# A change to a kernel

A Trainium2 kernel in raw Bass. Each change is traced through the code before it is run; then its result is given, and at the end why.

## The inputs

From the reference program:

~~~python
D_MODEL = 1024
BATCH = 1
SEQ = 512
DEPTH = 1
CHUNK = 64
QBLK = 128
MEM_LEN = 256
EPS = 1e-6
POOL_WIDTH = D_MODEL // 4
POOL_GROUPS = 4
POOL_GDIM = POOL_WIDTH // POOL_GROUPS
POOL_WINDOWS = (2, 4, 8, 16)
RWKV_WIDTH = D_MODEL // 4
RWKV_HEAD = 64
RWKV_HEADS = RWKV_WIDTH // RWKV_HEAD
D_DECAY_LORA = 64
D_AAA_LORA = 64
D_GATE_LORA = 128
RWKV_COLS = 3 * RWKV_WIDTH + D_DECAY_LORA + D_AAA_LORA + D_GATE_LORA
RWKV_SPLITS = tuple(int(i) for i in np.cumsum(
    [RWKV_WIDTH, RWKV_WIDTH, RWKV_WIDTH, D_DECAY_LORA, D_AAA_LORA]))
RWKV_GN_EPS = 64e-5
DIFF_WIDTH = D_MODEL // 2
DIFF_HEADS = 4
DIFF_VDIM = DIFF_WIDTH // DIFF_HEADS
DIFF_QK = DIFF_VDIM // 2
DIFF_COLS = 3 * DIFF_WIDTH
P_IN = POOL_WIDTH + RWKV_COLS + DIFF_COLS
XA_HEADS = 4
XA_HEAD = D_MODEL // XA_HEADS
D_FF = 2816
CONV_W = 3
F32 = jnp.float32
SGU_CHUNK = 128
SGU_GROUPS = 4
SGU_GROUP_DIM = 128
SGU_WIDTH = SGU_GROUPS * SGU_GROUP_DIM
N_HEADS = 8
HEAD_DIM = 64
IDX_HEADS = 8
IDX_DIM = 64
def setup_inputs(seed=0):
    out = dict(first_inputs(seed))
    for name, value in second_inputs(seed + 1).items():
        if name != "x":
            out[name + "_2"] = value
    for name, value in third_inputs(seed + 2).items():
        if name != "x":
            out[name + "_3"] = value
    return out
def setup_inputs(seed=0):
    import zlib
    import numpy as np
    out = dict(_drawn_inputs(seed))
    spreads = {}
    factors = {'xa_norm_g': 4.752, 'mem_norm_g': 3.297, 'xa_q_norm': 3.771, 'xa_k_norm': 4.059}
    for name, (base, spread) in spreads.items():
        noise = np.random.default_rng([zlib.crc32(name.encode()), seed]).standard_normal(out[name].shape)
        drawn = base * np.exp(spread * noise) if base else spread * noise
        out[name] = __import__('jax').numpy.asarray(drawn.astype(out[name].dtype))
    for name, factor in factors.items():
        out[name] = (out[name] * factor).astype(out[name].dtype)
    return out
~~~

## The kernel

This version passes the check below. Parts that the changes do not touch are left out, as marked.

~~~python
from contextlib import ExitStack, contextmanager
import math
import numpy as np
import concourse.bass as bass
from concourse import mybir
F32 = mybir.dt.float32
F32R = mybir.dt.float32r
ALU = mybir.AluOpType
ACT = mybir.ActivationFunctionType
AX = mybir.AxisListType.X
P = 128
D = 1024
KT = D // P
S = 512
# ... lines 15 to 20 left out
CH = 64
NCH = S // CH
HD = 64
# ... lines 24 to 45 left out
for _n, _c in [("mix_norm_g", KT), ("pool_scale", 2), ("rwkv_mu", 8), ("rwkv_w0", 2), ("rwkv_a0", 2),
               ("rwkv_k_k", 2), ("rwkv_k_a", 2), ("rwkv_r_k", 2), ("rwkv_ln_w", 2), ("rwkv_ln_b", 2),
               ("diff_q_norm", 1), ("diff_k_norm", 1), ("diff_subln", 1), ("xa_norm_g", KT),
               ("mem_norm_g", KT), ("xa_q_norm", 2), ("xa_k_norm", 2), ("ffn_norm_g", KT),
               ("ffn_conv_w", 3 * FT), ("ffn_conv_b", FT),
               ("norm1_g_2", KT), ("norm2_g_2", KT), ("norm_f_g_2", KT),
               ("fgt_bias_3", 1), ("gdn_a_log_3", 1), ("gdn_dt_bias_3", 1), ("gdn_conv_w_3", 4 * 12),
               ("gdn_norm_w_3", 1), ("gate_bias_3", 16), ("norm_mix_w_3", KT), ("norm_ffn_w_3", KT),
# ... lines 54 to 60 stand in the diff
    ident = np.eye(P)
    ones = np.ones((P, P))
    blk = (i[:, None] // HD == i[None, :] // HD) * 1.0
    half = HD // 2
    rot = np.zeros((P, P))
    for p in range(P):
        if p % HD < half:
            rot[p + half, p] = -1.0
        else:
            rot[p - half, p] = 1.0
    upper = (i[:, None] <= i[None, :]) * 1.0
    sq = np.concatenate([ident, ones, blk, rot, upper], axis=1)
    def level(n, l):
        a = np.arange(n)
# ... lines 75 to 83 stand in the diff
        lg[:C3, l] = level(C3, l)
    lg[:C3, LEVELS_G] = level(C3, 0).T
    lg[:C3, LEVELS_G + 1] = np.eye(C3)
    lg[:C3, LEVELS_G + 2] = c[:, None] > c[None, :]
    lg[:C3, LEVELS_G + 3] = c[:, None] < c[None, :]
    lg[:C3, LEVELS_G + 4] = c[:, None] <= c[None, :]
# ... lines 90 to 92 left out
    chunk_keep = np.broadcast_to((t % CH != 0) * 1.0, (P, S))
# ... lines 94 to 98 left out
    inv = np.float32(10000.0) ** (-np.arange(0, HD, 2, dtype=np.float32) / np.float32(HD))
    ang = (pos[None, :] * inv[:, None]).astype(np.float32)
# ... lines 101 to 104 left out
    parts = {"c_square": sq, "c_levels_r": lr, "c_levels_g": lg, "c_recip_count": recip_count,
# ... lines 106 to 108 left out
class Slabs:
    def __init__(self, nc, ctx, stream, total):
# ... lines 111 to 116 left out
        self.hi_ready, self.lo_ready, self.used = (ctx.enter_context(nc.semaphore(f"slabs_{n}"))
# ... lines 118 to 142 left out
        at = slice(j * D // of, (j + 1) * D // of)
# ... lines 144 to 150 left out
        at = slice(j * D // of, (j + 1) * D // of)
# ... lines 152 to 176 left out
    def __init__(self, K, ctx, steps, rows, shape, norm=None, parts=ROW_PARTS, at=None, split=0):
        self.parts, self.split = parts, split
        self.norm, self.tiles = norm, shape[0] if len(shape) > 1 else 1
        self.nc, self.slabs, self.rows, self.steps, self.n0 = K.nc, K.slabs, rows, steps, K.slabs.n
# ... lines 181 to 236 left out
    nc.tensor.matmul(to, lhsT[0], rhs[0], start=start, stop=False)
    nc.tensor.matmul(to, lhsT[0], rhs[1], start=False, stop=False)
    return nc.tensor.matmul(to, lhsT[1], rhs[0], start=False, stop=stop)
def warm(K, bank, count, cols=512):
    for _ in range(count):
        K.nc.tensor.matmul(K.ps[:, bank, 0:cols], K.ident, K.sq[:, 0:cols], start=True, stop=True)
class Chain:
    def __init__(self, eng, sem):
        self.eng, self.sem, self.n = eng, sem, 0
# ... lines 246 to 249 left out
class Core:
    def __init__(self, nc, ctx, stream, total):
        self.nc, self.ctx = nc, ctx
        self.ps = ctx.enter_context(nc.psum_tensor("ps", [P, 8, 512], F32))
# ... lines 254 to 258 left out
        self.xn = ctx.enter_context(nc.sbuf_tensor("xn", [P, KT, T3], F32))
        self.eps = ctx.enter_context(nc.sbuf_tensor("eps", [P, 7], F32))
        self.ident, self.ones, self.blk, self.rot, self.upper = (self.sq[:, n * P:(n + 1) * P] for n in range(5))
# ... lines 262 to 267 left out
    def sem(self, name):
        self.count += 1
        self.in_use.append(self.nc.alloc_semaphore(name=f"{name}_{self.count}"))
        return self.in_use[-1]
# ... lines 272 to 286 left out
    def pick(self, h, n, rows=8):
        return self.ident[0:rows, h:h + 1].to_broadcast((rows, n))
    def buf(self, ctx, name, shape, dtype=F32):
        self.count += 1
        return ctx.enter_context(self.nc.sbuf_tensor(f"{name}_{self.count}", shape, dtype))
# ... lines 292 to 300 left out
        both = ctx.enter_context(self.nc.sbuf_tensor(f"{name}_{self.count}", [P, skipped // 4 + 2 * words], F32R))
# ... lines 302 to 306 left out
    rows = space[:, 0:math.prod(shape[:-1]) * pitch].rearrange("p (r n) -> p r n", n=pitch)[:, :, 0:shape[-1]]
# ... lines 308 to 312 left out
    arrived, set_up = K.sem("inputs_arrived"), K.sem("eps_set")
# ... lines 314 to 335 left out
    def __init__(self, K, ctx, src, dst, gain, cols, arrived=None):
        self.arrived = arrived
        self.K, self.src, self.dst, self.gain, (self.lo, self.hi) = K, src, dst, gain, cols
        self.n = self.hi - self.lo
        self.tiles = [(a, min(a + P, self.n)) for a in range(0, self.n, P)]
# ... lines 341 to 347 left out
        K, nc = self.K, self.K.nc
# ... lines 349 to 353 left out
        for rows, a, b in self.lots:
            nc.scalar.activation(self.rstd[0:rows, a:b], K.ps[0:rows, 3 + a:3 + b, 0], ACT.Sqrt, bias=K.eps_col[0:rows, :], scale=1.0 / D).then_inc(self.rooted, 1)
    def tensor(self, pe):
        K, nc = self.K, self.K.nc
# ... lines 358 to 367 left out
        K, nc = self.K, self.K.nc
# ... lines 369 to 384 left out
def norm_stage(K, src, dst, gain, cols, transfers=None):
# ... lines 386 to 403 left out
def residual_norm(K, ctx, gain, cols, arrived=None):
    return Norm(K, ctx, lambda k: K.h[:, k, :], lambda k: K.xn[:, k, :], gain, cols, arrived)
class Group:
    def __init__(self, feed, banks, first, steps, filled, filled_before=0, joint=False):
        self.feed, self.banks, self.first, self.steps, self.filled, self.joint = feed, banks, first, steps, filled, joint
        self.before = filled_before
# ... lines 410 to 416 left out
    def products(self, pe, product, drained=None):
# ... lines 418 to 442 left out
    def __init__(self, K, ctx, gain, n, scale=None, known=False, arrived=None, src=None, like=None, apart=False, at=OPERAND_AT):
        self.K, self.n, self.arrived, self.bias = K, n, arrived, K.eps_col
# ... lines 445 to 453 left out
        self.tiles = [(a, min(a + P, n)) for a in range(0, n, P)]
# ... lines 455 to 462 left out
        K = self.K
        self.gain, self.split, self.known, self.before = gain, split, known, None
# ... lines 465 to 468 left out
        self.split, self.before = True, before
# ... lines 470 to 479 left out
        self.K.nc.vector.scalar_tensor_tensor(out=self.lo[:, k], in0=self.shaped(self.src(k)), scalar=self.K.vec(self.gain, k),
                                              in1=self.hi[:, k].bitcast(F32), op0=ALU.mult, op1=ALU.subtract).then_inc(self.lo_ready, 1)
# ... lines 482 to 493 left out
        K = self.K
# ... lines 495 to 499 left out
        K = self.K
        act.wait_ge(self.summed, 1)
        for rows, a, b in self.lots:
# ... lines 503 to 505 left out
        for rows, a, b in self.lots:
            self.K.nc.vector.reciprocal(self.rstd[0:rows, a:b], self.rstd[0:rows, a:b]).then_inc(self.inverted, 1)
    def spreads(self, pe):
        K = self.K
# ... lines 510 to 515 left out
        K = self.K
# ... lines 517 to 528 left out
        self.K.nc.vector.scalar_tensor_tensor(out=self.lo[:, k, META:T3], in0=self.h[:, k, 0:S], scalar=self.gains.both[:, k:k + 1],
                                              in1=self.hi[:, k, META:T3].bitcast(F32), op0=ALU.mult, op1=ALU.subtract).then_inc(self.lo_ready, 1)
# ... lines 531 to 556 left out
        self.K, self.ins, self.meta = K, ins, K.xn[:, :, 0:META]
        self.both, self.weight = (K.buf(ctx, f"carried_{n}", [P, KT]) for n in ("gains", "weight"))
# ... lines 559 to 561 left out
        K, nc = self.K, self.K.nc
        last = K.vec_all("norm_f_g_2")
# ... lines 564 to 572 left out
        self.K, self.h, self.to, self.rows, self.factor = K, K.h, K.xn, rows, factor
# ... lines 574 to 623 left out
    def __init__(self, K, rows, name, tiles, banks, behind=0, early=False, first=0):
        self.K, self.nc, self.slabs, self.rows, self.tiles, self.count = K, K.nc, K.slabs, rows, tiles, tiles + behind
# ... lines 626 to 632 left out
        self.drained = K.sem(f"{name}_drained")
    def tile(self, i):
        c = len(self.halves)
        b = (self.first + c * i) % self.cut
        return self.K.ps[:, b:b + c, 0:self.n // c]
# ... lines 638 to 645 left out
    def product(self, pe, i, at=None, beside=None):
        slabs, rows, n = self.slabs, self.rows, self.n0 + i
        at = self.tile(i) if at is None else at
# ... lines 649 to 670 left out
    def token_major(self, pe, i, j, banks, filled, beside=None):
        n, last = self.n0 + i, KT // 2 - 1
# ... lines 673 to 685 left out
        rows, slabs = self.rows, self.slabs
# ... lines 687 to 707 left out
        rows, slabs = self.rows, self.slabs
# ... lines 709 to 728 left out
    def __init__(self, K, ctx, name, rows, ups, downs, parts=None):
# ... lines 730 to 733 left out
        self.hid_hi_ready, self.hid_lo_ready, self.filled = (K.sem(f"{name}_{x}") for x in ("hid_hi_ready", "hid_lo_ready", "filled"))
# ... lines 735 to 742 left out
        slabs, rows, nc = self.slabs, self.rows, self.nc
# ... lines 744 to 815 left out
        self.K, self.then = K, then
        self.filled, self.added = K.sem("out_filled"), K.sem("h_added")
# ... lines 818 to 839 left out
        K, feed, then = self.K, self.feed, self.then
# ... lines 841 to 850 left out
        self.K, self.minus_lambda, self.ins = K, minus_lambda, ins
# ... lines 852 to 854 left out
        self.prod = K.buf(ctx, "lambda_products", [P, HD])
        self.arrived, self.summed, self.exped = (K.sem(n) for n in ("lambda_arrived", "lambda_summed", "lambda_exped"))
# ... lines 857 to 871 left out
class Pool:
    STEPS = 10
    def __init__(self, K, w, pool_u, y, ins):
        self.K, self.u, self.y, self.ins, self.w = K, pool_u, y, ins, w
        spare = K.xn[:].rearrange("p k t -> p (k t)")
        wide, n = 4 * (16 + S), 2 * S
        self.sums = spare[:, 0:wide].rearrange("p (n t i) -> p n t i", n=2, t=2)
        self.recip, self.diff = (spare[:, wide + j * n:wide + (j + 1) * n].rearrange("p (t i) -> p t i", t=2) for j in range(2))
        self.arrived, self.chain = K.sem("pool_arrived"), K.sem("pool_chain")
    def start_product(self):
        self.filled = self.K.sem("pool_filled")
# ... lines 883 to 886 left out
        nc, sums, diff = self.K.nc, self.sums, self.diff
# ... lines 888 to 906 left out
        K = self.K
# ... lines 908 to 910 left out
        K = self.K
# ... lines 912 to 915 left out
def front_1_stage(K, y, pool_u, z, V, diff_qk, diff_v, dist, minus_lambda, pooled, ins):
    nc = K.nc
    POOL, QK, DV, TILES = 8, 10, 18, 22
    TANH, KK, RK, NORM = 5, 8, 12, 13
    (gate, a_t, b_t, k_t, r_t, bonus, p_end) = V
# ... lines 921 to 923 left out
    rk = logw
# ... lines 925 to 930 left out
    with ExitStack() as local:
# ... lines 932 to 946 left out
        with K.stage() as block:
# ... lines 948 to 965 left out
            def _(pe):
                for i in range(TILES):
# ... lines 968 to 997 left out
                    if i == RK:
                        for t in range(2):
                            pe.wait_ge(kk_root, t + 1)
                            pe.wait_ge(rk_ready, t + 1)
                            nc.tensor.matmul(K.ps[:, 6 + t, :], K.blk, rk[:, t, :], start=True, stop=True).then_inc(rk_sum, 1)
# ... lines 1003 to 1063 left out
            def _(dve):
# ... lines 1065 to 1073 left out
                for i in range(TILES):
# ... lines 1075 to 1119 left out
                    if i == KK + 5:
                        dve.wait_ge(decays, 2)
                        dve.wait_ge(b_ready, 1)
                        nc.vector.scalar_tensor_tensor(out=a_t[:], in0=kk[:], scalar=-1.0, in1=p_before, op0=ALU.mult, op1=ALU.mult)
                        nc.vector.tensor_copy(p_end[:], p_now[:].rearrange("p t (c i) -> p t c i", i=CH)[:, :, :, CH - 1]).then_inc(weighed, 1)
                        lam.vector(dve, link)
            @block.gpsimd
            def _(pool):
# ... lines 1128 to 1137 left out
                nc.gpsimd.tensor_tensor(b_t[:], kk[:], iclr[:], ALU.mult).then_inc(b_ready, 1)
# ... lines 1139 to 1141 left out
                pool.wait_ge(b_ready, 1)
                nc.gpsimd.tensor_tensor(b_t[:], b_t[:], p_inv, ALU.mult).then_inc(k_ready, 1)
# ... lines 1144 to 1161 left out
def token_tiles_stage(K, jobs, rows, tiles):
    nc = K.nc
    ready, drained = K.sem("turned"), K.sem("turned_out")
# ... lines 1165 to 1181 left out
BASE, SQUARE = 16, 32
class LowerBlocks:
# ... lines 1184 to 1191 left out
    def turned(self, g, n):
        return self.wide[g * SQUARE:(g + 1) * SQUARE, n].rearrange("p s (e u) -> p s e u", e=2)
    def side(self, e, rows):
        return self.sides[0:rows, e:e + 1]
    def take(self, link):
# ... lines 1197 to 1205 left out
        link(nc.vector.scalar_tensor_tensor(out=self.lower, in0=self.wide[:, :, :, 0:BASE], scalar=self.side(0, rows), in1=self.lower, op0=ALU.mult, op1=ALU.add))
    def solve(self, link):
        nc, inverse, lower = self.nc, self.inverse, self.lower
        shape = (self.groups * SQUARE, self.sets)
        for j in range(BASE - 1):
            columns, rows = j + 1, BASE - 1 - j
            product = self.part[:, :, 0:columns * rows].rearrange("p n (s r) -> p n s r", s=columns)
            at = inverse[:, :, 0:columns, j + 1:BASE]
            link(nc.vector.tensor_tensor(product, inverse[:, :, 0:columns, j:j + 1].to_broadcast((*shape, columns, rows)),
                                         lower[:, :, j:j + 1, j + 1:BASE].to_broadcast((*shape, columns, rows)), ALU.mult))
            link(nc.vector.tensor_tensor(at, at, product, ALU.add))
    def place(self, link, placed):
        nc, rows = self.nc, self.groups * SQUARE
        for e in range(2):
            link(nc.vector.tensor_scalar(self.wide[:, :, :, e * BASE:(e + 1) * BASE], self.inverse.rearrange("p n s r -> p n r s"), self.side(e, rows), None, ALU.mult))
        for n in range(self.sets):
            for g in range(self.groups):
                last = nc.vector.transpose(self.windows(self.invT, g, n), self.turned(g, n))
            last.then_inc(placed, 1)
    def clear(self, eng, cleared):
        eng.memset(self.inverse, 0.0).then_inc(cleared, 1)
    def unit_diagonal(self, eng, cleared):
        for n in range(self.sets):
            eng.memset(self.inverse[:, n].rearrange("p s r -> p (s r)")[:, 0:BASE * BASE:BASE + 1], 1.0).then_inc(cleared, 1)
def rwkv_chunk_stage(K, V, tok, out, ins):
    nc = K.nc
    (_, a_t, b_t, k_t, r_t, _, _) = V
# ... lines 1233 to 1301 stand in the diff
                    for c in range(NCH):
                        last = nc.tensor.matmul(pair(q, b)[:, c, :], tokens[:, q, c * CH:(c + 1) * CH], heads[:, q, c, :], start=True, stop=True)
                    last.then_inc(filled[q], 1)
                warm(K, 0, 4)
                for q in range(PAIRS):
                    pe.wait_ge(b_ready, 2 * (q + 1))
                    products(q, 0, a_t, b_blocks)
                for q in range(PAIRS):
                    pe.wait_ge(a_ready, 2 * (q + 1))
                    products(q, 2, k_t, a_blocks)
                for q in range(PAIRS):
                    pe.wait_ge(r_ready, 2 * (q + 1))
# ... lines 1314 to 1378 stand in the diff
                dve.wait_ge(unit_set, 2)
# ... lines 1380 to 1395 stand in the diff
                    act.wait_ge(zero, count)
# ... lines 1397 to 1425 stand in the diff
        self.K, self.mem, self.k, self.v, self.ins = K, mem, k, v, ins
        self.rows = Rows(K, ctx, "mem_norm_g", MEM, src=mem, arrived=[a for a in (K.sem("mem_arrived_first"), K.sem("mem_arrived_rest")) for _ in range(KT // 2)])
        self.n0 = K.slabs.n
        K.slabs.n += self.SLABS
        self.k_out, self.v_out, self.half_filled = K.sem("xa_k_out"), K.sem("xa_v_out"), K.sem("xa_v_filled")
    def sync(self, sp):
# ... lines 1432 to 1434 left out
    def bank(self, j):
        return 7 - j % 2
    def product(self, pe, j):
# ... lines 1438 to 1440 left out
        if j < KT:
# ... lines 1442 to 1445 left out
            for m in range(KT):
                if j == 0:
                    pe.wait_ge(rows.lo_ready, m + 1)
                mm = exact(nc, K.ps[:, self.bank(j), 0:MEM], cut(part, m * P, (m + 1) * P), (rows.hi[:, m], rows.lo[:, m]), m == 0, m == KT - 1)
        else:
            half, step = divmod(j - KT, 4)
            if step == 0:
                pe.wait_ge(self.v_out if half else self.k_out, 2 if half else KT)
# ... lines 1454 to 1461 left out
    def take_key(self, dve, j):
# ... lines 1463 to 1466 left out
        K.nc.vector.tensor_tensor(self.k[:, j, :], K.ps[:, self.bank(j), 0:MEM], self.rows.scale, ALU.mult).then_inc(self.k_out, 1)
    def take_values(self, act, half):
        K = self.K
        for t in range(2):
            if t:
                act.wait_ge(K.slabs.used, self.n0 + KT + 4 * half + 4)
            else:
                act.wait_ge(self.half_filled, half + 1)
            K.nc.scalar.activation(self.v[:, t, half * 512:(half + 1) * 512], K.ps[:, 6 + t, :], ACT.Copy, scale=self.rows.rstd[:, t:t + 1]).then_inc(self.v_out, 1)
def rwkv_scan_stage(K, V, tok, mats, y, memory):
# ... lines 1477 to 1481 left out
    with ExitStack() as local:
# ... lines 1483 to 1487 left out
        u_filled, u_ready, s_filled, s_ready, y_filled, y_out, chain, cleared = (K.sem(n) for n in (
# ... lines 1489 to 1491 left out
        half = [slice(o * HD, (o + 1) * HD) for o in range(2)]
# ... lines 1493 to 1498 left out
        with K.stage() as block:
# ... lines 1500 to 1503 left out
            def _(act):
                for c in range(NCH):
# ... lines 1506 to 1512 left out
                    nc.scalar.activation(yraw[:, :, c * CH:(c + 1) * CH], pairs(P, 4 + c % 2, CH), ACT.Copy).then_inc(y_out, 1)
# ... lines 1514 to 1530 left out
            def _(pe):
# ... lines 1532 to 1562 left out
                pe.wait_ge(y_out, NCH)
                pe.wait_ge(u_ready, NCH)
# ... lines 1565 to 1573 left out
            def _(dve):
# ... lines 1575 to 1577 left out
                for c in range(NCH):
                    dve.wait_ge(u_filled, c + 1)
                    grid = K.ps[0:CH, c % 2, 0:4 * HD].rearrange("p (h i) -> p h i", i=HD)
                    nc.vector.tensor_tensor(uv_tok[0:CH, c, :].rearrange("p (h i) -> p h i", i=HD), grid, x2[:, :, c, :], ALU.add).then_inc(u_ready, 1)
# ... lines 1582 to 1592 left out
                    for q in range(PAIRS):
                        for o in range(2):
                            nc.vector.scalar_tensor_tensor(out=state[half[o], (c + 1) % 2, q, half[o]], in0=pairs(P, 2 + c % 2, P)[half[o], q, half[o]],
                                                           scalar=p_end[half[o], q, c:c + 1], in1=kept[half[o], q, :], op0=ALU.mult, op1=ALU.add).then_inc(s_ready, 1)
# ... lines 1597 to 1642 left out
def head_norm_stage(K, groups, beside, jobs, tile_rows, tile_count):
# ... lines 1644 to 1654 left out
    with ExitStack() as local:
        square = K.buf(local, "head_square", [P, firsts[G], most])
        rstd = K.buf(local, "head_rstd", [P, G, 2 * ((most + P - 1) // P)])
        pair = K.buf(local, "head_rstd_rows", [P, 2, (most + P - 1) // P, 2, HD])
# ... lines 1659 to 1668 left out
        turned, even_out, odd_out = K.sem("tok_turned"), K.sem("tok_even_out"), K.sem("tok_odd_out")
# ... lines 1670 to 1675 left out
        def take(e, n):
            src, place, t0, k = lots[n]
            e.wait_ge(turned, n + 1)
# ... lines 1679 to 1686 left out
        with K.stage() as block:
# ... lines 1688 to 1736 left out
            def _(act):
                for at in range(0, firsts[G], 2):
                    nc.scalar.activation(square[:, at, 0:sources[at].shape[-1]], sources[at], ACT.Square).then_inc(squared, 1)
                def roots(n):
                    _, _, width, times = groups[n]
# ... lines 1742 to 1791 left out
def attention_stage(K, units, rows, scores, value, place, bias=None, diagonal=None, parts=1, minus_lambda=None, width=HD, value_rows=None, first=None, own=None, woven=None):
# ... lines 1793 to 1801 left out
    EXP, NORM, TURN, TURN_OUT, VALUE, OUT = 1, 2, 3, 4, 5, 6
    KEEP = TURN - EXP + 2
# ... lines 1804 to 1807 left out
    with ExitStack() as local:
# ... lines 1809 to 1813 left out
        padded, spread, scored, maxed, exped, inverted, p_ready, turned, pT_out, o_filled, o_out, chain = (K.sem(n) for n in (
            "att_padded", "factors_spread", "scored", "maxed", "exped", "inverted", "p_ready", "p_turned", "pT_out", "o_filled", "o_out", "att_chain"))
        def bank(u, part, n):
            lo = (u % 2) * 1024 + part * 512
            return flat[0:rows, lo:lo + n]
# ... lines 1819 to 1824 left out
        with K.stage() as block:
# ... lines 1826 to 1945 left out
            def _(pool):
                if value_rows > rows:
                    nc.gpsimd.memset(pT[HD:value_rows], 0.0).then_inc(padded, 1)
                for u in range(U):
# ... lines 1950 to 1952 left out
                    inv = stat[0:rows, u % KEEP, 0, 3:4]
# ... lines 1954 to 1957 left out
def mixer_1(K, y, ins):
    nc = K.nc
    with ExitStack() as mix:
        z = K.buf(mix, "rwkv_z", [P, 8, 1 + S])
        with ExitStack() as rec:
# ... lines 1963 to 1988 left out
            a_tok = K.buf(rec, "a_tok", [CH, NCH, 256])
# ... lines 1990 to 1994 left out
            spare = z[:].rearrange("p k t -> p (k t)")
            x1 = spare[:, 0:2 * S].rearrange("p (q c i) -> p q c i", q=2, c=NCH)
            x2 = spare[0:CH, 2 * S:6 * S].rearrange("p (h c i) -> p h c i", h=4, c=NCH)
# ... lines 1998 to 2007 left out
def cross_front_stage(K, rows, q, k, y):
# ... lines 2009 to 2012 left out
    place = {lane: n for n, lane in enumerate(line)}
    with ExitStack() as local:
# ... lines 2015 to 2021 left out
        def width(lane):
# ... lines 2023 to 2118 left out
def conv_ffn_1(K, rows, y, then):
    nc = K.nc
    with ExitStack() as local:
# ... lines 2122 to 2128 left out
        conv, gelu, chain, multiplied = (K.sem(n) for n in ("conv_done", "gelu_done", "conv_chain", "ffn_multiplied"))
# ... lines 2130 to 2242 left out
def front_2_stage(K, sgu, rows, u, vg, q, v, k, k_odd, qi, ki, wi, scores, spare, ins):
    nc = K.nc
    IDX, QI, VG, KK, QQ, UU, VV, SLABS = 0, 1, 5, 9, 13, 17, 21, 25
# ... lines 2246 to 2258 left out
    place = {lane: n for n, lane in enumerate(line)}
    table, part, relu = spare[:, 0:2, :], spare[:, 2:4, :], spare[:, 4:6, :]
    wide_w = spare[:, 6, :]
    with ExitStack() as local:
# ... lines 2263 to 2269 left out
        def bank(j):
            return j % 6
# ... lines 2272 to 2463 left out
def gates_select_stage(K, rows, gate, scores, mask, spare, ins):
# ... lines 2465 to 2467 left out
    with ExitStack() as local:
# ... lines 2469 to 2474 left out
        arrived, chain = K.sem("causal_arrived"), K.sem("select_chain")
# ... lines 2476 to 2528 left out
class WovenMerge:
# ... lines 2530 to 2562 left out
    def drain(self, dve, m):
        if m % 2:
            dve.wait_ge(self.K.slabs.used, self.n0 + m // 2 + 1)
        else:
            dve.wait_ge(self.filled, m // 2 + 1)
        self.K.nc.vector.tensor_tensor(self.merged(m), self.K.ps[:, self.BANKS[m % 2], :], self.gate(m), ALU.mult).then_inc(self.drained, 1)
# ... lines 2569 to 2585 left out
def merge_stage(K, yb, gate, merged):
    nc = K.nc
    filled, gated = K.sem("merge_filled"), K.sem("merge_gated")
# ... lines 2589 to 2670 left out
def block_2_mixer(K, rows, y, ins):
    with ExitStack() as mix:
# ... lines 2673 to 2678 left out
        with ExitStack() as att:
            mask = K.buf(att, "dsa_mask", [P, 4, S])
# ... lines 2681 to 2700 left out
QUAD = 4
# ... lines 2702 to 2759 left out
def mix_in_3_stage(K, network, fq, fk, fv, gin, wide_heads, causal, scale, factor, ins):
    nc = K.nc
    TILES, GDN, FV, FQ, FK = 25, 1, 13, 17, 21
    NORM, TURN, SUMS = 16, FV + 2, 6
# ... lines 2764 to 3085 left out
def gdn_rates_stage(K, wide_heads, q, q0, tok, last_decay, k_wide, zeroed, keys, values, rooms, gate_rows, ins):
# ... lines 3087 to 3092 left out
    with ExitStack() as local:
        turned, turned_out, spread, chain, q_filled, q_out, last_in, picked, cleared, tiles_turned, tiles_out = (K.sem(n) for n in (
            "rates_turned", "rates_out", "rates_spread", "rates_chain", "q_filled", "q_out", "last_in", "pair_picked", "k_tok_cleared", "tok_turned", "tok_out"))
        masks_in, hi_ready, lower_cleared = K.sem("gdn_masks_in"), K.sem("gate_rows_hi_ready"), K.sem("lower_rows_cleared")
# ... lines 3097 to 3100 left out
        def tile(n):
            return K.ps[0:C3, 4 + n % 4, :]
# ... lines 3103 to 3249 left out
    def drain(self, dve, half):
        i, c = divmod(half, 2)
        at = slice(c * TAIL // 2, (c + 1) * TAIL // 2)
        if c:
            dve.wait_ge(self.K.slabs.used, self.n0 + i + 1)
        else:
            dve.wait_ge(self.half_done, i + 1)
            if i == 0:
                dve.wait_ge(self.y_stored, 16)
            if i >= 4:
                dve.wait_ge(self.stored[i % 4], 16 * (i // 4))
        self.K.nc.vector.tensor_tensor(self.raw(i)[:, at], self.K.ps[:, self.BANKS[c], 0:TAIL // 2], self.rows.scale[:, at], ALU.mult).then_inc(self.drained, 1)
# ... lines 3262 to 3298 left out
        def mask(n):
            return masks_in[:, n:n + 1, :].to_broadcast(SH)
# ... lines 3301 to 3304 left out
        def bank(q, b, rows=C3, columns=C3):
            return K.ps[0:rows, 4 * q + b, 0:QUAD * C3].rearrange("p (h i) -> p h i", i=C3)[:, :, 0:columns]
# ... lines 3307 to 3945 left out
~~~

## The check

Each version is built for the chip and then run in the instruction-level simulator with its race detector on. The run must end, and the outputs must be finite and agree with the reference within bounds. A version can fail by a data race, a semaphore race, a deadlock, NaN or inf, wrong values, a read of memory that it has not written, or a refusal by the build. The simulator fills memory that was never written with NaN and refuses most reads of bytes that still belong to an earlier tile.

## Change 1, to the kernel above

~~~diff
--- before.py
+++ after.py
@@ -54,7 +54,6 @@
                ("ffn_conv_w_3", 3 * 2 * FT), ("ffn_conv_b_3", 2 * FT), ("norm_final_w_3", KT)]:
     _vec(_n, _c)
 NVEC = sum(c for _, c in VEC_COLS.values())
-LEVELS_R = 6
 LEVELS_G = 7
 def shape_constants():
     i = np.arange(P)
@@ -75,9 +74,9 @@
         return ((a[:, None] >> (l + 1) == a[None, :] >> (l + 1)) & (a[:, None] >> l & 1 == 1)
                 & (a[None, :] >> l & 1 == 0)) * 1.0
     c = np.arange(CH)
-    pair = [c[:, None] > c[None, :], c[:, None] < c[None, :], c[:, None] <= c[None, :], level(CH, 0).T]
+    pair = [c[:, None] > c[None, :], c[:, None] < c[None, :], c[:, None] <= c[None, :]]
     sides = np.stack([i % 32 < 16, i % 32 >= 16], axis=1) * 1.0
-    lr = np.concatenate([np.tile(m, (2, 1)) for m in pair] + [np.kron(np.eye(2), level(CH, l)) for l in range(1, LEVELS_R)] + [sides], axis=1)
+    lr = np.concatenate([np.tile(m, (2, 1)) for m in pair] + [sides], axis=1)
     lg = np.zeros((P, LEVELS_G + 5, C3))
     c = np.arange(C3)
     for l in range(LEVELS_G):
@@ -1233,69 +1232,79 @@
     (a_tok, v_tok) = tok
     (x1, x2, rbk) = out
     rb, rk = rbk[0:CH], rbk[CH:P]
-    PAIRS, LV = 2, 2
+    PAIRS, LOTS = 2, 4
     with ExitStack() as local:
-        masks_in = K.buf(local, "rwkv_masks", [P, 4 * CH + (LEVELS_R - 1) * P + 2])
+        masks_in = K.buf(local, "rwkv_masks", [P, 3 * CH + 2])
         spare = K.xn[:].rearrange("p k t -> p (k t)")
-        amat, prod = (spare[:, n * PAIRS * NCH * P:(n + 1) * PAIRS * NCH * P].rearrange("p (q c i) -> p q c i", q=PAIRS, c=NCH) for n in range(2))
-        inv, invT, amask = (K.buf(local, n, [P, PAIRS, NCH, P]) for n in ("rwkv_inv", "rwkv_invT", "rwkv_A_level"))
+        amat, a_blocks = (spare[:, n * PAIRS * NCH * P:(n + 1) * PAIRS * NCH * P].rearrange("p (q c i) -> p q c i", q=PAIRS, c=NCH) for n in range(2))
+        r_blocks, invT, b_blocks = (K.buf(local, n, [P, PAIRS, NCH, P]) for n in ("rwkv_r_blocks", "rwkv_invT", "rwkv_b_blocks"))
         lower, inverse, part, wide = (K.buf(local, f"rwkv_lower_{n}", [P, 1, *shape]) for n, shape in (
             ("blocks", (BASE, BASE)), ("inverses", (BASE, BASE)), ("part", (BASE * BASE // 4,)), ("turned", (BASE, SQUARE))))
-        base = LowerBlocks(K, P // SQUARE, 1, lower[:], inverse[:], part[:], wide[:], masks_in[:, 4 * CH + (LEVELS_R - 1) * P:],
+        base = LowerBlocks(K, P // SQUARE, 1, lower[:], inverse[:], part[:], wide[:], masks_in[:, 3 * CH:],
                            amat.rearrange("p q c i -> p (q c i)"), invT[:].rearrange("p q c i -> p (q c i)"), P)
-        a_blocks, b_blocks, r_blocks = prod, amask, inv
+        inv, prod = r_blocks, a_blocks[:, :, :, 0:CH]
         akT = K.buf(local, "rwkv_akT", [P, PAIRS, 2, NCH, CH])[CH:P]
-        low = [amat[0:CH, q].rearrange("p c i -> p (c i)").rearrange("p (o c i) -> p o c i", o=2, c=NCH) for q in range(PAIRS)]
-        arrived, zeroed, zeroed_too, unit_set, chain, a_ready, b_ready, r_ready, placed, rk_out, rk_masked = (K.sem(n) for n in (
-            "masks_arrived", "blocks_zeroed", "A_zeroed", "unit_set", "chunk_chain", "a_blocks_ready", "b_blocks_ready", "r_blocks_ready",
-            "inverses_placed", "rk_out", "rk_masked"))
-        filled, drained, w_filled, w_out, masked, turned, inv_out, z_filled, z_out, d_filled, d_added, x_filled = (
-            [K.sem(f"rwkv_{n}_{q}") for q in range(PAIRS)] for n in (
-                "pairs_filled", "pairs_drained", "w_filled", "w_out", "masked", "turned", "inv_out", "z_filled", "z_out", "d_filled", "d_added", "x_filled"))
+        low = b_blocks[0:CH].rearrange("p q c i -> p q (c i)").rearrange("p q (o c i) -> p q o c i", o=2, c=NCH)
+        arrived, zeroed, b_zeroed, a_zeroed, unit_set, chain, a_ready, b_ready, r_ready, placed, ak_masked, rb_masked, w_filled, w_out, zh_filled, turned_h, zh_out, invh_out, dh_filled, low_out, low_ready, x_filled = (K.sem(f"rwkv_{n}") for n in (
+            "masks_arrived", "blocks_zeroed", "b_zeroed", "A_zeroed", "unit_set", "chunk_chain", "a_blocks_ready", "b_blocks_ready", "r_blocks_ready",
+            "inverses_placed", "ak_masked", "rb_masked", "w_filled", "w_out", "zh_filled", "turned_h", "zh_out", "invh_out", "dh_filled", "low_out", "low_ready", "x_filled"))
+        filled, drained, raw_out = ([K.sem(f"rwkv_{n}_{q}") for q in range(PAIRS)] for n in ("pairs_filled", "A_drained", "raw_out"))
+        z_filled, z_out, turned, inv_out, d_filled, d_added = ([K.sem(f"rwkv_{n}_{lot}") for lot in range(LOTS)] for n in (
+            "z_filled", "z_out", "turned", "inv_out", "d_filled", "d_added"))
         half = [slice(o * CH, (o + 1) * CH) for o in range(2)]
         AMAT, AK, RB, RK = range(4)
-        def mask(n):
-            return masks_in[0:CH, n * CH:(n + 1) * CH].unsqueeze(1).to_broadcast((CH, NCH, CH))
-        def level(l):
-            n = LEVELS_R - 1 - LV + l
-            return masks_in[:, 4 * CH + n * P:4 * CH + (n + 1) * P].unsqueeze(1).to_broadcast((P, NCH, P))
+        def mask(n, rows=slice(0, CH)):
+            return masks_in[rows, n * CH:(n + 1) * CH].unsqueeze(1).to_broadcast((CH, NCH, CH))
         def bank(q, b):
             return K.ps[:, 4 * q + b, :].rearrange("p (c i) -> p c i", i=CH)
-        def two_banks(q, b):
-            return K.ps[:, 4 * q + b:4 * q + b + 2, :].rearrange("p b (c i) -> p (b c) i", i=P)
+        def pair(q, b):
+            return K.ps[0:CH, 4 * q + b:4 * q + b + 2, :].rearrange("p b (c i) -> p (b c) i", i=P)
         def blocks(t, q, o):
             return t[half[o], q, :, half[o]]
         def vectors(t, q, o):
             return t[half[o], q, :].rearrange("p (c i) -> p c i", i=CH)
-        def pair(q, b):
-            return two_banks(q, b)[0:CH]
+        def of(t, lot, rows=slice(0, P)):
+            n = NCH // 2
+            return t[rows, lot // 2, lot % 2 * n:(lot % 2 + 1) * n]
+        def z_bank(lot, rows=P):
+            return K.ps[0:rows, 4 * (lot // 2) + lot % 2, 0:NCH // 2 * CH].rearrange("p (c i) -> p c i", i=CH)
+        def t_bank(lot, rows=P, width=P):
+            return K.ps[0:rows, 4 * (lot // 2) + 2 + lot % 2, 0:NCH // 2 * width].rearrange("p (c i) -> p c i", i=width)
+        def upper(x):
+            return x.rearrange("p (g e i) -> p g e i", e=2, i=BASE)[:, :, 1, :]
+        def head_bank(q, b):
+            return K.ps[0:SQUARE, 4 * q + b, 0:NCH * SQUARE].rearrange("p (c i) -> p c i", i=SQUARE)
+        def head_part(t, q, o):
+            return t[0:SQUARE, q, :, o * SQUARE:(o + 1) * SQUARE]
         with K.stage() as block:
             @block.sync
             def _(sp):
                 sp.dma_start(masks_in[:], ins["c_levels_r"]).then_inc(arrived, 16)
             @block.gpsimd
             def _(pool):
+                nc.gpsimd.memset(b_blocks[:, 1], 0.0).then_inc(b_zeroed, 1)
                 nc.gpsimd.memset(a_blocks, 0.0).then_inc(zeroed, 1)
                 nc.gpsimd.memset(r_blocks[:], 0.0).then_inc(zeroed, 1)
-                nc.gpsimd.memset(invT[:], 0.0).then_inc(zeroed, 1)
                 base.clear(nc.gpsimd, unit_set)
                 pool.wait_ge(unit_set, 1)
                 base.unit_diagonal(nc.gpsimd, unit_set)
+                nc.gpsimd.memset(invT[:], 0.0).then_inc(zeroed, 1)
+                pool.wait_ge(zeroed, 3)
                 pool.wait_ge(arrived, 16)
                 for q in range(PAIRS):
-                    pool.wait_ge(drained[q], 2)
-                    pool.wait_ge(filled[q], AMAT + 1)
-                    nc.gpsimd.tensor_tensor(amask[:, q], amat[:, q], level(0), ALU.mult).then_inc(masked[q], 1)
+                    pool.wait_ge(raw_out[q], 2)
+                    for o in range(2):
+                        nc.gpsimd.tensor_tensor(akT[:, q, o], akT[:, q, o], mask(1, half[1]), ALU.mult).then_inc(ak_masked, 1)
+                pool.wait_ge(placed, 1)
                 for q in range(PAIRS):
-                    pool.wait_ge(masked[q], 1)
+                    pool.wait_ge(raw_out[q], 6)
+                    for o in range(2):
+                        nc.gpsimd.tensor_tensor(rk[:, 2 * q + o], rk[:, 2 * q + o], mask(2, half[1]), ALU.mult).then_inc(rb_masked, 1)
+                pool.wait_ge(ak_masked, 2 * PAIRS)
+                pool.wait_ge(rb_masked, 2 * PAIRS)
                 for q in range(PAIRS):
                     for o in range(2):
-                        pool.wait_ge(rk_out, 2 * q + o + 1)
-                        nc.gpsimd.tensor_tensor(rk[:, 2 * q + o], rk[:, 2 * q + o], masks_in[CH:P, 2 * CH:3 * CH].unsqueeze(1).to_broadcast((CH, NCH, CH)), ALU.mult).then_inc(rk_masked, 1)
-                pool.wait_ge(rk_masked, 2 * PAIRS)
-                for q in range(PAIRS):
-                    pool.wait_ge(z_filled[q], 1)
-                    nc.gpsimd.tensor_tensor(amask[:, q], amat[:, q], level(1), ALU.mult).then_inc(masked[q], 1)
+                        nc.gpsimd.tensor_tensor(rb[:, 2 * q + o], rb[:, 2 * q + o], mask(2), ALU.mult)
             @block.tensor
             def _(pe):
                 def products(q, b, tokens, heads):
@@ -1314,65 +1323,74 @@
                     pe.wait_ge(drained[q], 2)
                     products(q, 0, b_t, r_blocks)
                 for q in range(PAIRS):
-                    pe.wait_ge(drained[q], 4)
+                    pe.wait_ge(raw_out[q], 2)
                     products(q, 2, k_t, r_blocks)
                 for q in range(PAIRS):
-                    pe.wait_ge(rk_out, 2 * q + 2)
+                    pe.wait_ge(raw_out[q], 6)
+                    pe.wait_ge(ak_masked, 2 * (q + 1))
                     for o in range(2):
                         h = 2 * q + o
                         for c in range(NCH):
                             last = nc.tensor.matmul(bank(q, 2 + o)[0:CH, c, :], akT[:, q, o, c, :], v_tok[:, c, h * HD:(h + 1) * HD], start=True, stop=True)
-                        last.then_inc(w_filled[q], 1)
+                        last.then_inc(w_filled, 1)
+                warm(K, 0, 5)
                 pe.wait_ge(placed, 1)
-                for l in range(LV):
-                    for q in range(PAIRS):
-                        if l:
-                            pe.wait_ge(d_added[q], l)
-                        else:
-                            pe.wait_ge(drained[q], 6)
-                        pe.wait_ge(masked[q], l + 1)
-                        for c in range(NCH):
-                            last = nc.tensor.matmul(two_banks(q, 0)[:, c, :], amask[:, q, c, :], invT[:, q, c, :], start=True, stop=True)
-                        last.then_inc(z_filled[q], 1)
-                        if l:
-                            pe.wait_ge(inv_out[q], l)
-                        else:
-                            pe.wait_ge(w_out[q], 2)
-                        for c in range(NCH):
-                            last = nc.tensor.transpose(two_banks(q, 2)[:, c, :], invT[:, q, c, :], K.ident)
-                        last.then_inc(turned[q], 1)
-                    for q in range(PAIRS):
-                        pe.wait_ge(z_out[q], l + 1)
-                        pe.wait_ge(inv_out[q], l + 1)
-                        for c in range(NCH):
-                            last = nc.tensor.matmul(two_banks(q, 0)[:, c, :], inv[:, q, c, :], prod[:, q, c, :], start=True, stop=True)
-                        last.then_inc(d_filled[q], 1)
+                for lot in range(LOTS):
+                    pe.wait_ge(w_out, 2 * (lot // 2 + 1))
+                    for c in range(NCH // 2):
+                        last = nc.tensor.matmul(z_bank(lot)[:, c, :], of(amat, lot)[:, c, :], upper(of(invT, lot)[:, c, :]), start=True, stop=True)
+                    last.then_inc(z_filled[lot], 1)
+                    for c in range(NCH // 2):
+                        last = nc.tensor.transpose(t_bank(lot)[:, c, :], of(invT, lot)[:, c, :], K.ident)
+                    last.then_inc(turned[lot], 1)
+                for lot in range(LOTS):
+                    pe.wait_ge(z_out[lot], 1)
+                    pe.wait_ge(inv_out[lot], 1)
+                    for c in range(NCH // 2):
+                        last = nc.tensor.matmul(z_bank(lot)[:, c, :], of(inv, lot)[:, c, :], of(prod, lot)[:, c, :], start=True, stop=True)
+                    last.then_inc(d_filled[lot], 1)
                 for q in range(PAIRS):
-                    pe.wait_ge(d_added[q], LV + 1)
-                    pe.wait_ge(inv_out[q], LV)
-                    for o in range(2):
-                        h = 2 * q + o
-                        for c in range(NCH):
-                            last = nc.tensor.matmul(bank(q, 2 * o)[0:CH, c, :], a_tok[:, c, h * HD:(h + 1) * HD], low[q][:, o, c, :], start=True, stop=True)
-                        last.then_inc(x_filled[q], 1)
-                        for c in range(NCH):
-                            last = nc.tensor.matmul(bank(q, 2 * o + 1)[0:CH, c, :], low[q][:, o, c, :], x2[:, h, c, :], start=True, stop=True)
-                        last.then_inc(x_filled[q], 1)
+                    for lot in (2 * q, 2 * q + 1):
+                        pe.wait_ge(d_added[lot], P // SQUARE)
+                    for c in range(NCH):
+                        for o in range(2):
+                            at = o * CH
+                            last = nc.tensor.matmul(head_bank(q, o)[:, c, :], amat[half[o], q, c, at:at + SQUARE], invT[half[o], q, c, at + SQUARE:at + CH], start=True, stop=True)
+                            if c == NCH - 1:
+                                last.then_inc(zh_filled, 1)
+                    for c in range(NCH):
+                        for o in range(2):
+                            rows = slice(o * CH, o * CH + SQUARE)
+                            last = nc.tensor.transpose(head_bank(q, 2 + o)[:, c, :], invT[rows, q, c, rows], K.ident[rows, rows])
+                            if c == NCH - 1:
+                                last.then_inc(turned_h, 1)
+                for h in range(2 * PAIRS):
+                    q, o = divmod(h, 2)
+                    pe.wait_ge(zh_out, h + 1)
+                    pe.wait_ge(invh_out, h + 1)
+                    for c in range(NCH):
+                        last = nc.tensor.matmul(head_bank(q, o)[:, c, :], head_part(inv, q, o)[:, c, :], head_part(prod, q, o)[:, c, :], start=True, stop=True)
+                    last.then_inc(dh_filled, 1)
+                for h in range(2 * PAIRS):
+                    q, o = divmod(h, 2)
+                    pe.wait_ge(low_ready, h + 1)
+                    for c in range(NCH):
+                        last = nc.tensor.matmul(bank(q, o)[0:CH, c, :], a_tok[:, c, h * HD:(h + 1) * HD], low[:, q, o, c, :], start=True, stop=True)
+                    last.then_inc(x_filled, 1)
+                    for c in range(NCH):
+                        last = nc.tensor.matmul(bank(q, 2 + o)[0:CH, c, :], low[:, q, o, c, :], x2[:, h, c, :], start=True, stop=True)
+                    last.then_inc(x_filled, 1)
             @block.vector
             def _(dve):
                 link = Chain(dve, chain)
-                def drain(q, n, b, to):
-                    dve.wait_ge(filled[q], n + 1)
-                    for o in range(2):
-                        nc.vector.tensor_tensor(to(o), pair(q, b)[:, :, half[o]], mask((0, 1, 2)[n]), ALU.mult).then_inc(drained[q], 1)
-                nc.vector.memset(b_blocks[:], 0.0).then_inc(zeroed_too, 1)
-                nc.vector.memset(amat, 0.0).then_inc(zeroed_too, 1)
-                dve.wait_ge(zeroed_too, 2)
+                nc.vector.memset(b_blocks[:, 0], 0.0).then_inc(b_zeroed, 1)
+                nc.vector.memset(amat, 0.0).then_inc(a_zeroed, 1)
+                dve.wait_ge(a_zeroed, 1)
                 dve.wait_ge(arrived, 16)
                 for q in range(PAIRS):
-                    drain(q, AMAT, 0, lambda o: blocks(amat, q, o))
-                for q in range(PAIRS):
-                    drain(q, AK, 2, lambda o: akT[:, q, o])
+                    dve.wait_ge(filled[q], AMAT + 1)
+                    for o in range(2):
+                        nc.vector.tensor_tensor(blocks(amat, q, o), pair(q, 0)[:, :, half[o]], mask(0), ALU.mult).then_inc(drained[q], 1)
                 for q in range(PAIRS):
                     dve.wait_ge(drained[q], 2)
                 base.take(link)
@@ -1380,16 +1398,18 @@
                 base.solve(link)
                 dve.wait_ge(zeroed, 3)
                 base.place(link, placed)
-                for q in range(PAIRS):
-                    drain(q, RB, 0, lambda o: rb[:, 2 * q + o])
-                for l in range(LV):
-                    for q in range(PAIRS):
-                        dve.wait_ge(d_filled[q], l + 1)
-                        if l < LV - 1:
-                            nc.vector.tensor_tensor(invT[:, q], two_banks(q, 0), invT[:, q], ALU.add).then_inc(d_added[q], 1)
-                        else:
-                            for o in range(2):
-                                nc.vector.tensor_tensor(low[q][:, o], two_banks(q, 0)[half[o], :, half[o]], blocks(invT, q, o), ALU.add).then_inc(d_added[q], 1)
+                dve.wait_ge(placed, 1)
+                for lot in range(LOTS):
+                    dve.wait_ge(d_filled[lot], 1)
+                    for g in range(P // SQUARE):
+                        rows = slice(g * SQUARE, g * SQUARE + BASE)
+                        at = of(invT, lot, rows)[:, :, g * SQUARE + BASE:(g + 1) * SQUARE]
+                        nc.vector.tensor_tensor(at, z_bank(lot)[rows, :, g * BASE:(g + 1) * BASE], at, ALU.add).then_inc(d_added[lot], 1)
+                for h in range(2 * PAIRS):
+                    q, o = divmod(h, 2)
+                    dve.wait_ge(dh_filled, h + 1)
+                    dve.wait_ge(low_out, h + 1)
+                    nc.vector.tensor_copy(low[0:SQUARE, q, o, :, SQUARE:CH], head_bank(q, o)).then_inc(low_ready, 1)
             @block.scalar
             def _(act):
                 def place(to, src, ready, zero, count):
@@ -1397,29 +1417,40 @@
                     for q in range(PAIRS):
                         for o in range(2):
                             nc.scalar.activation(blocks(to, q, o), vectors(src, q, o), ACT.Copy).then_inc(ready, 1)
-                place(b_blocks, b_t, b_ready, zeroed_too, 1)
+                def copy(n, b, to):
+                    for q in range(PAIRS):
+                        act.wait_ge(filled[q], n + 1)
+                        for o in range(2):
+                            nc.scalar.activation(to(q, o), pair(q, b)[:, :, half[o]], ACT.Copy).then_inc(raw_out[q], 1)
+                place(b_blocks, b_t, b_ready, b_zeroed, 2)
                 place(a_blocks, a_t, a_ready, zeroed, 1)
+                copy(AK, 2, lambda q, o: akT[:, q, o])
                 place(r_blocks, r_t, r_ready, zeroed, 2)
-                for q in range(PAIRS):
-                    act.wait_ge(filled[q], RK + 1)
-                    for o in range(2):
-                        nc.scalar.activation(rk[:, 2 * q + o], pair(q, 2)[:, :, half[o]], ACT.Copy).then_inc(rk_out, 1)
-                for q in range(PAIRS):
-                    for o in range(2):
-                        act.wait_ge(w_filled[q], o + 1)
-                        nc.scalar.activation(x2[:, 2 * q + o], bank(q, 2 + o)[0:CH], ACT.Copy).then_inc(w_out[q], 1)
-                for l in range(LV):
-                    for q in range(PAIRS):
-                        act.wait_ge(z_filled[q], l + 1)
-                        nc.scalar.activation(prod[:, q], two_banks(q, 0), ACT.Copy).then_inc(z_out[q], 1)
-                        act.wait_ge(turned[q], l + 1)
-                        nc.scalar.activation(inv[:, q], two_banks(q, 2), ACT.Copy).then_inc(inv_out[q], 1)
-                for q in range(PAIRS):
-                    for o in range(2):
-                        act.wait_ge(x_filled[q], 2 * o + 1)
-                        nc.scalar.activation(x1[half[o], q], bank(q, 2 * o)[0:CH], ACT.Copy)
-                        act.wait_ge(x_filled[q], 2 * o + 2)
-                        nc.scalar.activation(x2[:, 2 * q + o], bank(q, 2 * o + 1)[0:CH], ACT.Copy)
+                copy(RB, 0, lambda q, o: rb[:, 2 * q + o])
+                copy(RK, 2, lambda q, o: rk[:, 2 * q + o])
+                for h in range(2 * PAIRS):
+                    act.wait_ge(w_filled, h + 1)
+                    nc.scalar.activation(x2[:, h], bank(h // 2, 2 + h % 2)[0:CH], ACT.Copy).then_inc(w_out, 1)
+                for lot in range(LOTS):
+                    act.wait_ge(z_filled[lot], 1)
+                    nc.scalar.activation(of(prod, lot), z_bank(lot), ACT.Copy).then_inc(z_out[lot], 1)
+                    act.wait_ge(turned[lot], 1)
+                    nc.scalar.activation(of(inv, lot), t_bank(lot), ACT.Copy).then_inc(inv_out[lot], 1)
+                for h in range(2 * PAIRS):
+                    q, o = divmod(h, 2)
+                    act.wait_ge(zh_filled, h + 1)
+                    nc.scalar.activation(head_part(prod, q, o), head_bank(q, o), ACT.Copy).then_inc(zh_out, 1)
+                    act.wait_ge(turned_h, h + 1)
+                    nc.scalar.activation(head_part(inv, q, o), head_bank(q, 2 + o), ACT.Copy).then_inc(invh_out, 1)
+                    if o:
+                        for side in range(2):
+                            nc.scalar.activation(low[:, q, side], blocks(invT, q, side), ACT.Copy).then_inc(low_out, 1)
+                for h in range(2 * PAIRS):
+                    q, o = divmod(h, 2)
+                    act.wait_ge(x_filled, 2 * h + 1)
+                    nc.scalar.activation(x1[half[o], q], bank(q, o)[0:CH], ACT.Copy)
+                    act.wait_ge(x_filled, 2 * h + 2)
+                    nc.scalar.activation(x2[:, h], bank(q, 2 + o)[0:CH], ACT.Copy)
 class Memory:
     SLABS = 16
     def __init__(self, K, ctx, mem, k, v, ins):
~~~

### Trace

1. Hunks in order.
 - `LEVELS_R` goes.
 - `c_levels_r` becomes three tiled masks plus `sides`, 3·64+2 columns.
 - `masks_in` has that width. `amask` goes. `r_blocks`, `invT`, `b_blocks` are the buffers; `inv` aliases `r_blocks`, `prod` aliases the first 64 columns of `a_blocks`, and `low` aliases `b_blocks[0:CH]`.
 - The semaphores are redrawn, and new views are defined: `of`, `z_bank`, `t_bank`, `upper`, `head_bank`, `head_part`.
 - GpSimd masks akT, rk and rb.
 - PE works in four lots, then per head.
 - DVE masks only AMAT, adds lot deltas and copies the head deltas.
 - ACT copies AK, RB, RK raw, then z, inv, low and x.

2. Constants. `pair` has 3 entries, so `sides` starts at 192, which is what `masks_in[:, 3 * CH:]` gives. Mask indices in use are 0, 1 and 2. `np.tile(m, (2, 1))` repeats the rows, so `mask(1, half[1])` on partitions 64-127 holds the same triangle. Old use (AMAT 0, AK 1, RB 2, RK 2) matches the new. Other users of the removed columns or of `LEVELS_R` would stand in unprinted lines.

3. Semaphores. The unpacking has 22 targets and 22 names. With 3·2 and 6·4 more the stage takes 52 against 35 before. The core has 256; `K.sem` keeps an `in_use` list, and its release is unprinted. SBUF shrinks: one mask buffer loses 64+640 floats per partition.

4. Zeroing. `b_blocks[:, 1]` is cleared by GpSimd and `b_blocks[:, 0]` by DVE, both into `b_zeroed`; ACT's `place(b_blocks, b_t, b_ready, b_zeroed, 2)` waits for the total, so neither increment can stand in for the other. `zeroed` rises a_blocks 1, r_blocks 2, invT 3, all from GpSimd; ACT waits 1 and 2, DVE waits 3 before `base.place`. `amat` is cleared under `a_zeroed`, waited at 1. `unit_set` reaches 2 (clear, then one set).

5. First products. AMAT goes to banks 4q, 4q+1; DVE drains to `drained[q]` = 2, and PE's RB waits for that. AK goes to banks 4q+2, 4q+3; ACT's two copies make `raw_out[q]` = 2, and RK waits for 2. RB copies take it to 4, RK to 6. Could ACT block PE in a circle? ACT order is place b, place a, AK copies, place r, RB, RK. PE AK needs only a; PE RB needs r, placed after the AK copies, which need only PE's AK. No circle.

6. akT masks. GpSimd waits `raw_out[q]` 2 and multiplies in place; PE's w product waits `ak_masked` 2(q+1) and `raw_out[q]` 6. The second also frees banks 4q+2, 4q+3 (RK read) and 4q, 4q+1 (RB read). The added `warm(K, 0, 5)` writes bank 0, last read by ACT's RB copies of q=0, covered by `raw_out[0]` 6. Operands are all in SBUF, so the PSUM ban on GpSimd does not apply.

7. rk and rb masks. rk waits `raw_out[q]` 6. rb has no wait naming it, yet RB is increments 3 and 4 of the same ACT queue, so 6 includes them. Nobody else in the stage reads rb or rk. The last rb products carry no increment; nor do ACT's final x copies, in the old code or the new, and the stage exit is unprinted.

8. Lots. z banks are 0, 1, 4, 5; t banks 2, 3, 6, 7, each 4·128 = 512 floats. Lots 0 and 1 wait `w_out` 2 (banks 2, 3 read), lots 2 and 3 wait 4. `upper` yields [128, 4, 16], 64 elements, for a 64-column output; element counts agree, and whether the builder also wants equal rank is not printed.

9. Is the unmasked `amat` right? z = AᵀInvT on the second-16 columns of each 32-group. InvT is 16-block diagonal, so column block g sums j over the group's second 16 rows. Then `inv` as lhsT gives InvT·z, with row i' mixing only i of its own 16-block. DVE adds only rows g·32..g·32+15, where i lies in the group's first 16. That is exactly the masked InvT·A₂₁ᵀ·InvT. Output columns g·16..g·16+15 correspond to invT columns g·32+16..g·32+31: `at` agrees. Starts 0, 32, 64, 96 are aligned for both operands.

10. Overwrites in the lots. ACT writes `inv` over `r_blocks`, last read by RK, and `prod` over `a_blocks`, last read by AK; both precede `z_filled` in PE order, and the Trainium skill (TensorE page) has MATMULs starting and ending in program order. d overwrites z in z_bank after `z_out[lot]`. DVE then edits invT, whose transposes precede `d_filled[lot]` on PE. `d_added[lot]` gets 4 = `P // SQUARE`, which is the waited value.

11. Head level. For o=1, lhsT is amat[64:128, ..., 64:96] and rhs invT[64:128, ..., 96:128]: same start, K=64, M=32, N=32, output [32, 32]. The o=0 and o=1 products come from different row tiles and can overlap; would they collide? The Trainium skill's PSUM page says different row tiles of one tiling mode in one bank and quadrant raise an error; here o=0 uses bank 4q and o=1 bank 4q+1, and transposes use 4q+2 and 4q+3. The banks differ. They were free: `d_added` for both lots covers 4q, 4q+1, and `inv_out` for every lot was awaited for the others.

12. Head algebra. z covers i in the first 32 and j effectively in the second 32. The transpose of invT's first 32-block gives Inv₁₁; as lhsT it produces InvT₁₁·z, the upper-right block. `K.ident[rows, rows]` is a diagonal block on the same partitions as the data. For h=0 waits are `zh_out` 1 and `invh_out` 1; for h=3, 4 and 4. `zh_filled` rises o=0 then o=1 at c=7, so h+1 fits.

13. low. At o=1 ACT copies both sides of q: `low_out` 2, then 4. invT is final, since `zh_filled` follows both `d_added` waits. DVE for h waits `low_out` h+1, side o of q, and `dh_filled` h+1, then overwrites rows 0-31, columns 32-63. b_blocks was last read by AMAT. ACT h=2 needs `zh_filled` 3, issued before any dh product, so no deadlock.

14. x. PE waits `low_ready` h+1: bank 4q+o has been read by DVE. Bank 4q+2+o was read before `invh_out` h+1, already awaited. `x_filled` is 2h+1 then 2h+2, and ACT overwrites x2[:, h] only after its reader's increment. x2's first values were covered by `w_out` 4.

15. Weighing. No fault was found. The riskiest access is `low` over `b_blocks` with the ACT copy followed by the DVE patch, closed by `dve.wait_ge(low_out, h + 1)`; next come the two row tiles, closed by their separate banks. Residual doubt lies in the 3-D moving operand and the unprinted users of the constants. The forecast is a pass.

Verdict before the run: it passes the check (chance of passing: 87 in 100).

### Result

The version passed the check. It also gave the right result on a Trainium2 chip.

## Why change 1 passed

A near version failed with a data race:

~~~text
PsumBankConflict: PSUM bank conflict (core 0): PE WRITE(ps) and the earlier PE WRITE(ps) both use PSUM bank 0, partitions 0-31, and nothing orders them: the earlier instruction is PE instruction #913 and engine PE is only synchronized with PE instructions through #900. PSUM collision: two Tensor Engine matmuls from different row tiles (stationary operands at SBUF partitions 0 and 64, tiling mode 64x32) write the same PSUM bank quadrant (partitions 0-31 and 0-31) without ordering. The PE array runs different row tiles of one tiling mode concurrently; on trn2 this is NRT error 1004 (PSUM_COLLISION) at 4 or more fp32 columns per matmul and silently wrong sums at 1-2 columns.
[cut]
~~~

From that version to this one (the hunks that bear on the fault; 2 others are left out):

~~~diff
--- before.py
+++ after.py
@@ -1273,6 +1273,8 @@
         def upper(x):
             return x.rearrange("p (g e i) -> p g e i", e=2, i=BASE)[:, :, 1, :]
-        def heads_of(x, width=SQUARE):
-            return [x[..., o * width:(o + 1) * width] for o in range(2)]
+        def head_bank(q, b):
+            return K.ps[0:SQUARE, 4 * q + b, 0:NCH * SQUARE].rearrange("p (c i) -> p c i", i=SQUARE)
+        def head_part(t, q, o):
+            return t[0:SQUARE, q, :, o * SQUARE:(o + 1) * SQUARE]
         with K.stage() as block:
             @block.sync
@@ -1347,36 +1350,35 @@
                         last = nc.tensor.matmul(z_bank(lot)[:, c, :], of(inv, lot)[:, c, :], of(prod, lot)[:, c, :], start=True, stop=True)
                     last.then_inc(d_filled[lot], 1)
-                for lot in range(LOTS):
-                    pe.wait_ge(d_added[lot], P // SQUARE)
-                    for c in range(NCH // 2):
+                for q in range(PAIRS):
+                    for lot in (2 * q, 2 * q + 1):
+                        pe.wait_ge(d_added[lot], P // SQUARE)
+                    for c in range(NCH):
                         for o in range(2):
                             at = o * CH
-                            last = nc.tensor.matmul(heads_of(z_bank(lot, SQUARE))[o][:, c, :], of(amat, lot, half[o])[:, c, at:at + SQUARE],
-                                                    of(invT, lot, half[o])[:, c, at + SQUARE:at + CH], start=True, stop=True)
-                    last.then_inc(z_filled[lot], 1)
-                    for c in range(NCH // 2):
+                            last = nc.tensor.matmul(head_bank(q, o)[:, c, :], amat[half[o], q, c, at:at + SQUARE], invT[half[o], q, c, at + SQUARE:at + CH], start=True, stop=True)
+                            if c == NCH - 1:
+                                last.then_inc(zh_filled, 1)
+                    for c in range(NCH):
                         for o in range(2):
                             rows = slice(o * CH, o * CH + SQUARE)
-                            last = nc.tensor.transpose(heads_of(t_bank(lot, SQUARE, CH))[o][:, c, :], of(invT, lot, rows)[:, c, rows], K.ident[rows, rows])
-                    last.then_inc(turned[lot], 1)
-                for lot in range(LOTS):
-                    pe.wait_ge(z_out[lot], 2)
-                    pe.wait_ge(inv_out[lot], 2)
-                    for c in range(NCH // 2):
-                        for o in range(2):
-                            last = nc.tensor.matmul(heads_of(z_bank(lot, SQUARE))[o][:, c, :], heads_of(of(inv, lot, slice(0, SQUARE)))[o][:, c, :],
-                                                    heads_of(of(prod, lot, slice(0, SQUARE)))[o][:, c, :], start=True, stop=True)
-                    last.then_inc(d_filled[lot], 1)
-                for q in range(PAIRS):
-                    for lot in (2 * q, 2 * q + 1):
-                        pe.wait_ge(d_added[lot], P // SQUARE + 2)
-                    for o in range(2):
-                        h = 2 * q + o
-                        for c in range(NCH):
-                            last = nc.tensor.matmul(bank(q, o)[0:CH, c, :], a_tok[:, c, h * HD:(h + 1) * HD], low[:, q, o, c, :], start=True, stop=True)
-                        last.then_inc(x_filled, 1)
-                        for c in range(NCH):
-                            last = nc.tensor.matmul(bank(q, 2 + o)[0:CH, c, :], low[:, q, o, c, :], x2[:, h, c, :], start=True, stop=True)
-                        last.then_inc(x_filled, 1)
+                            last = nc.tensor.transpose(head_bank(q, 2 + o)[:, c, :], invT[rows, q, c, rows], K.ident[rows, rows])
+                            if c == NCH - 1:
+                                last.then_inc(turned_h, 1)
+                for h in range(2 * PAIRS):
+                    q, o = divmod(h, 2)
+                    pe.wait_ge(zh_out, h + 1)
+                    pe.wait_ge(invh_out, h + 1)
+                    for c in range(NCH):
+                        last = nc.tensor.matmul(head_bank(q, o)[:, c, :], head_part(inv, q, o)[:, c, :], head_part(prod, q, o)[:, c, :], start=True, stop=True)
+                    last.then_inc(dh_filled, 1)
+                for h in range(2 * PAIRS):
+                    q, o = divmod(h, 2)
+                    pe.wait_ge(low_ready, h + 1)
+                    for c in range(NCH):
+                        last = nc.tensor.matmul(bank(q, o)[0:CH, c, :], a_tok[:, c, h * HD:(h + 1) * HD], low[:, q, o, c, :], start=True, stop=True)
+                    last.then_inc(x_filled, 1)
+                    for c in range(NCH):
+                        last = nc.tensor.matmul(bank(q, 2 + o)[0:CH, c, :], low[:, q, o, c, :], x2[:, h, c, :], start=True, stop=True)
+                    last.then_inc(x_filled, 1)
             @block.vector
             def _(dve):
@@ -1401,13 +1403,12 @@
                     dve.wait_ge(d_filled[lot], 1)
                     for g in range(P // SQUARE):
-                        rows = slice(g * SQUARE, (g + 1) * SQUARE)
+                        rows = slice(g * SQUARE, g * SQUARE + BASE)
                         at = of(invT, lot, rows)[:, :, g * SQUARE + BASE:(g + 1) * SQUARE]
                         nc.vector.tensor_tensor(at, z_bank(lot)[rows, :, g * BASE:(g + 1) * BASE], at, ALU.add).then_inc(d_added[lot], 1)
-                for lot in range(LOTS):
-                    dve.wait_ge(d_filled[lot], 2)
-                    dve.wait_ge(low_out, 2 * (lot // 2 + 1))
-                    for o in range(2):
-                        to = low[0:SQUARE, lot // 2, o, lot % 2 * NCH // 2:(lot % 2 + 1) * NCH // 2, SQUARE:CH]
-                        nc.vector.tensor_copy(to, heads_of(z_bank(lot, SQUARE))[o]).then_inc(d_added[lot], 1)
+                for h in range(2 * PAIRS):
+                    q, o = divmod(h, 2)
+                    dve.wait_ge(dh_filled, h + 1)
+                    dve.wait_ge(low_out, h + 1)
+                    nc.vector.tensor_copy(low[0:SQUARE, q, o, :, SQUARE:CH], head_bank(q, o)).then_inc(low_ready, 1)
             @block.scalar
             def _(act):
@@ -1436,14 +1437,13 @@
                     act.wait_ge(turned[lot], 1)
                     nc.scalar.activation(of(inv, lot), t_bank(lot), ACT.Copy).then_inc(inv_out[lot], 1)
-                rows = slice(0, SQUARE)
-                for lot in range(LOTS):
-                    act.wait_ge(z_filled[lot], 2)
-                    nc.scalar.activation(of(prod, lot, rows), z_bank(lot, SQUARE), ACT.Copy).then_inc(z_out[lot], 1)
-                    act.wait_ge(turned[lot], 2)
-                    nc.scalar.activation(of(inv, lot, rows)[:, :, 0:CH], t_bank(lot, SQUARE, CH), ACT.Copy).then_inc(inv_out[lot], 1)
-                    if lot % 2:
-                        q = lot // 2
-                        for o in range(2):
-                            nc.scalar.activation(low[:, q, o], blocks(invT, q, o), ACT.Copy).then_inc(low_out, 1)
+                for h in range(2 * PAIRS):
+                    q, o = divmod(h, 2)
+                    act.wait_ge(zh_filled, h + 1)
+                    nc.scalar.activation(head_part(prod, q, o), head_bank(q, o), ACT.Copy).then_inc(zh_out, 1)
+                    act.wait_ge(turned_h, h + 1)
+                    nc.scalar.activation(head_part(inv, q, o), head_bank(q, 2 + o), ACT.Copy).then_inc(invh_out, 1)
+                    if o:
+                        for side in range(2):
+                            nc.scalar.activation(low[:, q, side], blocks(invT, q, side), ACT.Copy).then_inc(low_out, 1)
                 for h in range(2 * PAIRS):
                     q, o = divmod(h, 2)
~~~

The fragile place is the 32-wide level. `amat[half[o], ...]` starts at partition 0 for o=0 and at 64 for o=1, while both [32, 32] outputs land on partitions 0-31. `head_bank(q, o)` keeps them apart: banks 4q and 4q+1, with the transposes in 4q+2 and 4q+3. When the later delta products write 4q+o from row tile 0, `pe.wait_ge(zh_out, h + 1)` has first ordered them behind the z product and its read.

The near version put both heads in one bank through `heads_of(z_bank(lot, SQUARE))[o]`, at disjoint columns. For lot 0 that is bank 0, partitions 0-31. The message gives exactly that bank, row tiles 0 and 64 and tiling mode 64x32, so K=64 and M=32. This points to the z products; the transposes there have K=32. Which loop trip #913 belongs to is not printed.

The rule, in both the message and the Trainium skill's PSUM page, is that matmuls of different row tiles of one tiling mode may not write one bank quadrant unordered. Program order on PE does not suffice there.

The near version also added all 32 rows of each group. Rows in the second 16 hold a nonzero product of the unmasked `amat`, so wrong values were likely next (not run). `g * SQUARE + BASE` as the row end now stops that.

The trace in hindsight. Step 11 decided it: it asked whether the two row tiles share a bank and closed the question with 4q against 4q+1. Step 9 supports the value side, since only the first 16 rows of each group are added. The recounts hold: 22 + 6 + 24 = 52 semaphores against 11 + 24 = 35, and 898 - 194 = 704 floats less in the mask buffer. Steps 2, 3 and 7 leaned on left-out lines: other users of the constants, semaphore release and the stage exit. The pass settles for the checker the rank of the `upper` operand, the removed constants and the increments missing at the stage's end. Step 15 put `low` above the row tiles; the near run shows that the row tiles were the place that actually broke.

To carry over. When a change splits a full-array matmul into per-head matmuls whose operands start at different partitions, list row tile, tiling mode, PSUM bank and output quadrant for each pair; different row tiles of one tiling mode that write the same quadrant need different banks, or a wait or an explicit drain between them, even at disjoint columns.
